# A change to a kernel

A Trainium2 kernel in raw Bass. Each change is traced through the code before it is run; then its result is given, and at the end why.

## The inputs

From the reference program:

~~~python
D_MODEL = 1024
BATCH = 1
SEQ = 512
DEPTH = 1
MIX_WIDTH = D_MODEL
N_MIXERS = 4
GROUP_WIDTH = MIX_WIDTH // N_MIXERS
HEADS_PER_GROUP = 4
HEAD_DIM = GROUP_WIDTH // HEADS_PER_GROUP
CONV_WIDTH = 31
MOBA_BLOCK = 256
MOBA_TOPK = 3
Q_CHUNK = 128
N_BUCKETS = 32
T5_MAX_DISTANCE = 128
POOL_WINDOWS = (2, 4, 8, 16)
N_POOL_GROUPS = len(POOL_WINDOWS)
POOL_GROUP_WIDTH = GROUP_WIDTH // N_POOL_GROUPS
SGU_CHUNK = 128
N_EXPERTS = 32
TOP_K = 4
D_FF = D_MODEL
SWIGLU_LIMIT = 7.0
SWIGLU_ALPHA = 1.702
EXPERT_BLOCK = 128
EPS = 1e-6
CONV_IN = 2 * GROUP_WIDTH
ATTN_IN = 3 * GROUP_WIDTH
POOL_IN = GROUP_WIDTH
SGU_IN = 2 * GROUP_WIDTH
CONV_OFF = 0
ATTN_OFF = CONV_OFF + CONV_IN
POOL_OFF = ATTN_OFF + ATTN_IN
SGU_OFF = POOL_OFF + POOL_IN
IN_WIDTH = SGU_OFF + SGU_IN
kernel_name = "hybrid_conv_moba_pool_sgu_moe"
_drawn_inputs = setup_inputs
def setup_inputs(seed: int = 0) -> dict:
    key = jax.random.key(seed)
    ks = jax.random.split(key, 28)
    f32 = jnp.float32
    def nrm(k, shape, scale):
        return jax.random.normal(k, shape, f32) * scale
    L, D, GW, H = DEPTH, D_MODEL, GROUP_WIDTH, HEADS_PER_GROUP
    return {
        'x': nrm(ks[0], (BATCH, SEQ, D), 1.0),
        'c': nrm(ks[1], (BATCH, D), 1.0),
        'w_mod': nrm(ks[2], (L, D, 6 * D), 0.5 * D ** -0.5),
        'b_mod': nrm(ks[3], (L, 6 * D), 0.02),
        'norm1_g': 1.0 + nrm(ks[4], (L, D), 0.05),
        'w_in': nrm(ks[5], (L, D, IN_WIDTH), D ** -0.5),
        'conv_w': nrm(ks[6], (L, CONV_WIDTH, GW), CONV_WIDTH ** -0.5),
        'conv_b': nrm(ks[7], (L, GW), 0.02),
        'conv_norm_g': 1.0 + nrm(ks[8], (L, GW), 0.05),
        'conv_norm_b': nrm(ks[9], (L, GW), 0.02),
        'rel_bias': nrm(ks[10], (N_BUCKETS, H), 0.3),
        'pool_w': nrm(ks[11], (L, N_POOL_GROUPS, POOL_GROUP_WIDTH, POOL_GROUP_WIDTH), POOL_GROUP_WIDTH ** -0.5),
        'pool_scale': 1.0 + nrm(ks[12], (L, GW), 0.05),
        'sgu_norm_g': 1.0 + nrm(ks[13], (L, GW), 0.05),
        'sgu_norm_b': nrm(ks[14], (L, GW), 0.02),
        'sgu_w': nrm(ks[15], (L, H, SGU_CHUNK, SGU_CHUNK), SGU_CHUNK ** -0.5),
        'sgu_b': 1.0 + nrm(ks[16], (L, H, SGU_CHUNK), 0.05),
        'mix_out_g': 1.0 + nrm(ks[17], (L, MIX_WIDTH), 0.05),
        'w_out': nrm(ks[18], (L, MIX_WIDTH, D), MIX_WIDTH ** -0.5),
        'norm2_g': 1.0 + nrm(ks[19], (L, D), 0.05),
        'router_w': nrm(ks[20], (L, D, N_EXPERTS), D ** -0.5),
        'router_b': nrm(ks[21], (L, N_EXPERTS), 0.01),
        'exp_w1': nrm(ks[22], (L, N_EXPERTS, D, 2 * D_FF), D ** -0.5),
        'exp_b1': nrm(ks[23], (L, N_EXPERTS, 2 * D_FF), 0.02),
        'exp_w2': nrm(ks[24], (L, N_EXPERTS, D_FF, D), D_FF ** -0.5),
        'exp_b2': nrm(ks[25], (L, N_EXPERTS, D), 0.02),
        'final_norm_g': 1.0 + nrm(ks[26], (D,), 0.05),
    }
def setup_inputs(seed=0):
    import zlib
    import numpy as np
    out = dict(_drawn_inputs(seed))
    spreads = {}
    factors = {'norm1_g': 2.842,
     'conv_b': 5.931,
     'conv_norm_g': 12.008,
     'conv_norm_b': 27.186,
     'pool_scale': 15.239,
     'sgu_norm_g': 31.628,
     'sgu_norm_b': 64.0,
     'sgu_b': 23.323,
     'mix_out_g': 3.122,
     'router_b': 22.847,
     'exp_b1': 8.0,
     'exp_b2': 23.769,
     'norm2_g': 2.673}
    for name, (base, spread) in spreads.items():
        noise = np.random.default_rng([zlib.crc32(name.encode()), seed]).standard_normal(out[name].shape)
        drawn = base * np.exp(spread * noise) if base else spread * noise
        out[name] = jnp.asarray(drawn.astype(out[name].dtype))
    for name, factor in factors.items():
        out[name] = (out[name] * factor).astype(out[name].dtype)
    return out
~~~

## The kernel

This version passes the check below. Parts that the changes do not touch are left out, as marked.

~~~python
import math
from contextlib import ExitStack
import numpy as np
import concourse.bass as bass
from concourse import mybir
ALU = mybir.AluOpType
# ... lines 7 to 12 stand in the diff
D, S = 1024, 512
NT = S // P
KC = D // P
GW, NH, HD = 256, 4, 64
TAPS = 31
PADT = TAPS - 1
NE, TOPK, DFF = 32, 4, 1024
LIM, ALPHA, EPS = 7.0, 1.702, 1e-6
MAXBLK = NE + S * TOPK // P
# ... lines 22 to 67 left out
def build(nc, a, consts_d, buckets_d, out_d):
    with ExitStack() as ctx:
        def sb(name, shape, dt=F32):
# ... lines 71 to 81 stand in the diff
        sguw_r = colsT[:, 5, :].rearrange("p (h j) -> p h j", h=NH)
        pc = sb("pc", [P, R_N + 2 * TAPS])
        taps = pc[:, R_N:R_N + 2 * TAPS]
        cond = sb("cond", [P, KC])
        mod = sb("mod", [P, 48])
        gs1 = sb("gs1", [P, KC])
        gs2 = sb("gs2", [P, KC])
        st = sb("st", [P, 160])
# ... lines 90 to 94 left out
        def view(kb, n):
            return arena[:, kb * 256:kb * 256 + n]
# ... lines 97 to 106 left out
        poolw = view(55, 2 * P).rearrange("p (c d) -> p c d", c=2)
        gate2 = view(56, D)
        bias_row = view(40, NDIST)[0:NH, :]
# ... lines 110 to 134 stand in the diff
        i8 = routing[:, 672:704].bitcast(U32).rearrange("p (t k) -> p t k", t=NT)
        i8f = routing[:, 704:736].rearrange("p (t k) -> p t k", t=NT)
        gk = routing[:, 736:752].rearrange("p (t k) -> p t k", t=NT)
        gsum = routing[:, 752:756]
        cnt = routing[:, 768:800]
# ... lines 140 to 150 stand in the diff
        cur_out = sb("cur_out", [P, 1], U32)
        cur_tok = sb("cur_tok", [P, 1], U32)
        cmp_be = view(0, MAXBLK * NE).rearrange("p (b e) -> p b e", b=MAXBLK)
        ps = ctx.enter_context(nc.psum_tensor("ps", [P, 8, 512], F32))
# ... lines 155 to 160 stand in the diff
        eps = cst[:, C_EPS:C_EPS + 1]
        def col(r):
            return pc[:, r:r + 1]
        l_cst, l_par, l_x, l_row, l_sgu = (sem("l_" + n) for n in ("cst", "par", "x", "row", "sgu"))
        l_w1 = [sem(f"l_w1_{k}") for k in range(KC)]
        l_w2 = [sem(f"l_w2_{c}") for c in range(4)]
        l_bt, l_x1, l_be, l_pw = (sem("l_" + n) for n in ("bt", "x1", "be", "pw"))
        l_fin = [sem(f"l_fin_{t}") for t in range(NT)]
        st_bias, st_h2, st_out = (sem("st_" + n) for n in ("bias", "h2", "out"))
        names = """e_act e_glu m_modA t_par c_par c_cond v_ss a_ss v_var a_sd v_xn t_bias c_bias v_mod0 m_mod0 c_mod t_hT a_hT
# ... lines 171 to 184 stand in the diff
        wout_r = a["w_out"].rearrange("l (c j p) n -> (l c) p j n", p=P, j=2)
        w1_r = a["exp_w1"].rearrange("l e (k p) n -> (l e) k p n", p=P)
        w2_r = a["exp_w2"].rearrange("l e (c p j) n -> (l e) c p (j n)", p=P, j=2)
        ys_r = ys_d.rearrange("(t p k) d -> t p (k d)", p=P, k=TOPK)
        out_r = out_d.rearrange("b (t p) d -> (b t) p d", p=P)
        N_PAR = 12
        def part(t):
            return slice(P * t, P * (t + 1))
# ... lines 193 to 199 left out
        def settle(eng):
            eng.wait_ge(s["v_tables"], 1)
        block = ctx.enter_context(nc.Block())
        @block.sync
        def _(sp):
# ... lines 205 to 222 left out
            for i in range(2 * KC):
# ... lines 224 to 228 left out
                else:
                    sp.dma_start(dst[:, 0, :], wmod_r[i - KC][:, 2, :]).then_inc(l_w2[i % 4], 16)
                    sp.dma_start(dst[:, 1, :], wmod_r[i - KC][:, 5, :]).then_inc(l_w2[i % 4], 16)
            for c in range(4):
                sp.wait_ge(s["g_added"], 2 * KC - 3 + c)
                sp.dma_start(w2_slots[:, c, :].rearrange("p (j n) -> p j n", j=2), wout_r[c]).then_inc(l_w2[c], 16)
            for k in range(KC):
                sp.wait_ge(s["p_proj"], NPROJ)
                sp.dma_start(w1_slots[:, k, :], w1_r[0, k]).then_inc(l_w1[k], 16)
# ... lines 238 to 257 stand in the diff
                    sp.dma_start(w2_slots[:, c, :], w2_r[e, c]).then_inc(l_w2[c], 16)
            ge0 = sp.value_load(bendi[0:1, 0:1], min_val=0, max_val=MAXBLK - 1)
            load_w1(1, ge0)
            with sp.Fori(2, NE) as e:
                ge_w1 = sp.value_load(bendi[0:1, bass.ds(e - 1, 1)], min_val=0, max_val=MAXBLK - 1)
                load_w1(e, ge_w1)
                ge_w2 = sp.value_load(bendi[0:1, bass.ds(e - 2, 1)], min_val=0, max_val=MAXBLK - 1)
                load_w2(e - 1, ge_w2)
# ... lines 266 to 280 stand in the diff
            for i, name in enumerate(("conv_norm_g", "conv_norm_b", "pool_scale", "sgu_norm_g", "sgu_norm_b")):
                pool.dma_start(lrows[:, i, :], a[name].to_broadcast([P, GW])).then_inc(l_row, 16)
            pool.dma_start(rb_sb[:], a["router_b"].to_broadcast([P, NE])).then_inc(l_row, 16)
# ... lines 284 to 299 left out
            for i in range(2 * KC):
# ... lines 301 to 303 left out
                if i % KC == 0:
                    nc.gpsimd.tensor_copy(acc12, w2_slots[:, i % 4, :]).then_inc(s["g_added"], 1)
                else:
                    pool.wait_ge(s["g_added"], i)
                    nc.gpsimd.tensor_tensor(acc12, acc12, w2_slots[:, i % 4, :], ALU.add).then_inc(s["g_added"], 1)
            pool.wait_ge(s["v_attO"], NA)
            pool.wait_ge(s["v_sguE"], 8)
# ... lines 311 to 316 stand in the diff
            pool.wait_ge(l_be, 96)
            nc.gpsimd.tensor_copy(b_bf, b_f32[0:96, :]).then_inc(s["g_bf"], 1)
            pool.wait_ge(s["g_bf"], 1)
            nc.gpsimd.tensor_tensor(b_f32[0:96, :], b_f32[0:96, :], b_bf, ALU.subtract).then_inc(s["g_bf"], 1)
            pool.wait_ge(s["g_bf"], 2)
            nc.gpsimd.tensor_copy(b_bf[32:64, :], b_f32[32:64, :]).then_inc(s["g_bf"], 1)
            nc.gpsimd.tensor_copy(b_bf[64:96, :], b_f32[64:96, :]).then_inc(s["g_bf"], 1)
            pool.wait_ge(s["g_bf"], 4)
            nc.gpsimd.tensor_tensor(b_f32[64:96, :], b_f32[64:96, :], b_bf[64:96, :], ALU.subtract).then_inc(s["g_bf"], 1)
            pool.wait_ge(s["g_bf"], 5)
            nc.gpsimd.tensor_copy(b_bf[64:96, :], b_f32[64:96, :]).then_inc(s["g_bf"], 1)
            def gather(g):
                pool.wait_ge(b_idx, g + 1)
                nc.gpsimd.tensor_copy(cur_tok[:], idx_tok[:, bass.ds(g, 1)]).then_inc(b_cur, 1)
                pool.wait_ge(b_cur, g + 1)
                pool.sem_inc(b_issued, 1)
                pool.indirect_dma_start(xg, None, h2_d, bass.IndirectOffsetOnAxis(ap=cur_tok[:], axis=0)).then_inc(b_gat, 16)
            def scatter(g):
                pool.wait_ge(b_yev, g + 2)
                nc.gpsimd.tensor_copy(cur_out[:], idx_out[:, bass.ds(g, 1)]).then_inc(b_curs, 1)
                pool.wait_ge(b_curs, g + 1)
                pool.sem_inc(b_issued, 1)
# ... lines 339 to 357 stand in the diff
            act.wait_ge(l_cst, 16)
            act.wait_ge(s["c_par"], 1)
            nc.scalar.activation(cond[:], pc[:, R_C:R_C + KC], ACT.Silu).then_inc(s["c_cond"], 1)
            act.wait_ge(l_x, 16)
            for t in range(NT):
                nc.scalar.activation(rows[:, t, :], x_sb[:, t, :], ACT.Square, accum_out=st[:, t:t + 1]).then_inc(s["a_ss"], 1)
            sq = [0]
# ... lines 365 to 373 left out
            for k in range(KC):
                act.wait_ge(s["t_hT"], k + 1)
                nc.scalar.activation(colsT[:, k, :], ps[:, k % 2, :], ACT.Identity, bias=mod[:, k:k + 1],
                                     scale=gs1[:, k:k + 1]).then_inc(s["a_hT"], 1)
            for i, (kind, n, _) in enumerate(PROJ):
# ... lines 379 to 390 left out
                if i >= 2:
                    c = i - 2
                    act.wait_ge(l_w2[c % 4], 16 * (c // 4 + 1) if c < KC else 32 * (c // 4))
                    nc.scalar.activation(w2_slots[:, c % 4, :], w2_slots[:, c % 4, :], ACT.Copy,
                                         scale=cond[:, c % KC:c % KC + 1]).then_inc(s["a_scaled"], 1)
# ... lines 396 to 399 left out
            def att_exp(i):
# ... lines 401 to 403 left out
                nc.scalar.activation(prob[:, i % 2, 0:n], prob[:, i % 2, 0:n], ACT.Exp, bias=st[:, 64 + i:65 + i],
                                     accum_out=st[:, 80 + i:81 + i]).then_inc(s["a_att"], 1)
# ... lines 406 to 420 left out
            for t in range(NT):
                for m in range(4):
                    nc.scalar.activation(sq_dump, rows[:, t, GW * m:GW * m + GW], ACT.Square,
                                         accum_out=st[:, 96 + 4 * t + m:97 + 4 * t + m]).then_inc(s["a_ss"], 1)
                    act.wait_ge(s["a_ss"], NT + 4 * t + m + 1)
            own_root(st[:, 112:128], st[:, 96:112], GW, NT + 16)
            for k in range(KC):
                act.wait_ge(s["t_mixT"], k + 1)
                nc.scalar.activation(colsT[:, k, :], ps[:, k % 2, :], ACT.Copy, scale=col(R_MIX + k)).then_inc(s["a_mixT"], 1)
            for t in range(NT):
                act.wait_ge(s["v_x1"], t + 1)
                nc.scalar.activation(rows[:, t, :], x1[:, t, :], ACT.Square, accum_out=st[:, 128 + t:129 + t]).then_inc(s["a_ss"], 1)
# ... lines 433 to 483 stand in the diff
        def _(dve):
            V = nc.vector
            chain = [0]
            def link(ins):
                chain[0] += 1
                ins.then_inc(s["v_chain"], 1)
                dve.wait_ge(s["v_chain"], chain[0])
# ... lines 491 to 535 left out
                V.tensor_copy(dst[q, 0:lag], src[q, 0:lag]).then_inc(s["v_chain"], 1)
# ... lines 537 to 625 left out
            for t in range(NT):
                r = rows[:, t, :].rearrange("p (m c) -> p m c", m=4)
                V.tensor_tensor(r, r, st[:, 112 + 4 * t:116 + 4 * t, None].to_broadcast([P, 4, GW]), ALU.mult).then_inc(s["v_mixed"], 1)
            for t in range(NT):
# ... lines 630 to 633 left out
                link(V.tensor_tensor(gated, po, gate1, ALU.mult))
                V.tensor_tensor(x1[:, t, :], x1[:, t, :], gated, ALU.add).then_inc(s["v_x1"], 1)
# ... lines 636 to 643 stand in the diff
            for t in range(NT):
                link(V.max(v8[:, t, :], lg[:, t, :]))
                link(V.max_index(i8[:, t, :], v8[:, t, :], lg[:, t, :]))
            link(V.tensor_copy(i8f, i8))
            V.tensor_tensor(gk, v8[:, :, 0:TOPK], v8[:, :, 0:1].to_broadcast([P, NT, TOPK]), ALU.subtract).then_inc(s["v_gexp"], 1)
# ... lines 649 to 674 left out
            for b in range(1, S // P):
                link(V.scalar_tensor_tensor(nblk, cnt, float(P * b), nblk, ALU.is_gt, ALU.add))
# ... lines 677 to 682 stand in the diff
                                 bstart[:, None, :].to_broadcast([P, NT, NE]), ALU.add))
            link(V.tensor_tensor(pos, pos, memb, ALU.mult))
            dve.wait_ge(s["g_bf"], 6)
# ... lines 686 to 692 left out
            last_b = dve.value_load(bendi[0:1, NE:NE + 1], min_val=0, max_val=MAXBLK - 2)
            def one_hot(g):
                e = dve.value_load(egi[0:1, bass.ds(g, 1)], min_val=0, max_val=NE - 1)
                dve.wait_ge(b_tab, g)
                for t in range(NT):
                    last = V.tensor_scalar(hot[:, t, :], slot_no, pos[:, t, bass.ds(e, 1)], None, ALU.is_equal)
                last.then_inc(b_hot, 1)
                dve.wait_ge(b_hot, g + 1)
                V.tensor_scalar(slot_no, slot_no, float(P), None, ALU.add).then_inc(b_chain, 1)
                dve.wait_ge(b_chain, g + 1)
            def table(g):
                dve.wait_ge(b_tab, g + 1)
                V.tensor_scalar(idx_out[:, bass.ds(g, 1)], ps[:, 6, 0:1], float(EMPTY), None, ALU.add)
                V.tensor_copy(idx_tok[:, bass.ds(g, 1)], ps[:, 6, 1:2])
                V.tensor_copy(gcol[:, bass.ds(g, 1)], ps[:, 6, 2:3]).then_inc(b_idx, 1)
# ... lines 708 to 761 stand in the diff
            def turn(bank, k, src, ev, done):
                for t in range(NT):
# ... lines 764 to 767 left out
            T.transpose(ps[:, 0, 0:R_N], parms[0:R_N, :], ident[0:R_N, 0:R_N]).then_inc(s["t_par"], 1)
            T.transpose(ps[:, 0, R_N:R_N + 2 * TAPS], taps_r, ident[0:2 * TAPS, 0:2 * TAPS]).then_inc(s["t_par"], 1)
# ... lines 770 to 880 left out
            last.then_inc(s["m_mod"], 1)
            pe.wait_ge(s["v_mixed"], NT)
            for k in range(KC):
                if k >= 2:
# ... lines 885 to 890 stand in the diff
                pe.wait_ge(l_w2[c], 112)
            for t in range(NT):
# ... lines 893 to 915 left out
            for t in range(NT):
                for j in range(t + 1):
                    T.matmul(ps[:, 3, NE * t:NE * t + NE], strict if j == t else ones, memb[:, j, :],
                             start=(j == 0), stop=(j == t))
# ... lines 920 to 999 stand in the diff
        "exp_w1", "exp_b1", "exp_w2", "exp_b2", "final_norm_g"]
# ... lines 1001 to 1017 left out
~~~

## The check

Each version is built for the chip and then run in the instruction-level simulator with its race detector on. The run must end, and the outputs must be finite and agree with the reference within bounds. A version can fail by a data race, a semaphore race, a deadlock, NaN or inf, wrong values, a read of memory that it has not written, or a refusal by the build. The simulator fills memory that was never written with NaN and refuses most reads of bytes that still belong to an earlier tile. The race detector takes semaphore waits and drains, with what follows from them, as order. Queue order serves between TensorE's matmuls and transposes, except in the row-tile case below; on another engine it does not order a compute instruction's write after an earlier compute instruction's read, whatever the distance. It also counts as data races, when nothing orders them, two engines on one PSUM bank and 32-partition quadrant, reads included; two matmuls from different row tiles of one tiling mode into one bank and quadrant; and two Pool instructions in which different Q7 cores both read or both write the same 16 partitions, the cores being counted from each operand's start partition. A wait on an engine's compute instruction covers its earlier compute instructions. Most reads of SBUF or PSUM bytes last written under another tensor's name are refused, padding included.

## Change 1, to the kernel above

~~~diff
--- before.py
+++ after.py
@@ -7,6 +7,7 @@
 ACT = mybir.ActivationFunctionType
 AX = mybir.AxisListType
 F32 = mybir.dt.float32
+F32R = mybir.dt.float32r
 BF16 = mybir.dt.bfloat16
 U32 = mybir.dt.uint32
 P = 128
@@ -71,11 +72,13 @@
             return ctx.enter_context(nc.sbuf_tensor(name, shape, dt))
         def sem(name):
             return ctx.enter_context(nc.semaphore(name))
-        w1_slots = sb("w1_slots", [P, KC, 2 * DFF])
-        w2_slots = sb("w2_slots", [P, 4, 2048])
+        hl_at = (nc.sbuf_base + 31) // 32 * 32
         rows = sb("rows", [P, NT, D])
         colsT = sb("colsT", [P, KC, S])
         arena = sb("arena", [P, 16384])
+        arena_at = hl_at + 32 * 1024
+        w1_slots = sb("w1_slots", [P, KC, 2 * DFF])
+        w2_slots = sb("w2_slots", [P, 4, 2048])
         cst = sb("cst", [P, C_N])
         parms, taps_r, sgub_r = colsT[:, 0, 0:P], colsT[0:2 * TAPS, 1, 0:P], colsT[0:NH, 2, 0:P]
         buckets = colsT[0:NBUCK + 1, 3:5, :].rearrange("p a s -> p (a s)")[:, 0:NDIST]
@@ -110,25 +113,32 @@
         dense = pT[:, 2:4, :].rearrange("p c s -> p (c s)")
         sqv = pT[:, 0:2, :].rearrange("p c s -> p (c s)")
         b_f32 = view(0, 3072)
-        b_bf = view(12, 1536).bitcast(BF16)[0:96, :]
+        gate2 = view(12, D)
         x1 = view(18, NT * D).rearrange("p (t c) -> p t c", t=NT)
-        gated = view(38, D)
-        sq_dump = view(42, GW)
-        g2row = view(46, D)
+        g2row = view(34, D)
+        gated = view(46, D)
         gate1 = view(50, D)
-        a_g, a_s, a_l = (view(4 * i, DFF) for i in range(3))
-        aT = view(34, D).rearrange("p (c s) -> p c s", c=KC)
-        xT = view(38, D).rearrange("p (c s) -> p c s", c=KC)
-        xg = view(42, D)
-        y_sb = view(46, D)
-        hot = view(50, NT * P).rearrange("p (t s) -> p t s", t=NT)
-        selA = view(52, P // 2).bitcast(BF16)
-        selB = arena[:, 52 * 256 + P // 2:52 * 256 + P].bitcast(BF16)
-        routing = view(60, 1024)
-        fin_g = rows[:, 0, :]
+        sq_dump = view(54, GW)
+        b_bf = view(57, 1536).bitcast(BF16)[0:96, :]
+        HI, LO = 0, 1
+        NRING = 3
+        w_ring = nc.alloc_sbuf_tensor_at("w_ring", [P, NRING, 2, 2048], F32R, offset=hl_at)
+        a_g, a_s, a_l = (view(16 + 4 * i, DFF) for i in range(3))
+        aT = nc.alloc_sbuf_tensor_at("aT", [P, 2, KC, P], F32R, offset=arena_at + 28 * 1024)
+        xT = nc.alloc_sbuf_tensor_at("xT", [P, 2, KC, P], F32R, offset=arena_at + 36 * 1024)
+        xg = view(44, D)
+        y_sb = view(48, D)
+        hot = view(52, NT * P).rearrange("p (t s) -> p t s", t=NT)
+        selA = view(54, P // 2).bitcast(BF16)
+        selB = arena[:, 54 * 256 + P // 2:54 * 256 + P].bitcast(BF16)
+        fin_x1 = w2_slots[:, :, 0:D]
+        fin_gate2 = w2_slots[:, 0, D:2 * D]
+        fin_g = w2_slots[:, 1, D:2 * D]
+        fin_sq = w2_slots[:, 2, D:2 * D]
+        routing = view(50, 1024)
         lg = routing[:, 0:NT * NE].rearrange("p (t e) -> p t e", t=NT)
         memb = routing[:, 128:256].rearrange("p (t e) -> p t e", t=NT)
-        pos = routing[:, 256:384].rearrange("p (t e) -> p t e", t=NT)
+        pos = view(63, 128).rearrange("p (t e) -> p t e", t=NT)
         eqk = routing[:, 384:512].rearrange("p (t e) -> p t e", t=NT)
         tmpk = routing[:, 512:640].rearrange("p (t e) -> p t e", t=NT)
         v8 = routing[:, 640:672].rearrange("p (t k) -> p t k", t=NT)
@@ -140,11 +150,11 @@
         nblk = routing[:, 800:832]
         bend = routing[:, 832:864]
         bstart = routing[:, 864:896]
-        slot_no = routing[:, 896:1024]
-        vtab = view(53, NT * NE * 4).rearrange("p (t e c) -> p t e c", t=NT, c=4)
+        slot_no = arena[:, 63 * 256 + 128:64 * 256]
+        vtab = view(55, NT * NE * 4).rearrange("p (t e c) -> p t e c", t=NT, c=4)
         egf = sb("egf", [P, MAXBLK])
         egi = sb("egi", [P, MAXBLK], U32)
-        bendi = sb("bendi", [P, NE + 1], U32)
+        bendi = sb("bendi", [P, NE + 2], U32)
         idx_out = sb("idx_out", [P, MAXBLK], U32)
         idx_tok = sb("idx_tok", [P, MAXBLK], U32)
         gcol = sb("gcol", [P, MAXBLK])
@@ -155,6 +165,8 @@
         bias_d = nc.dram_tensor("bias_scratch", [NH, NDIST], F32).ap()
         skew_d = nc.dram_tensor("skew_scratch", [NH, P, NDIST], F32).ap()
         h2_d = nc.dram_tensor("h2_scratch", [S, D], F32).ap()
+        x1_d = nc.dram_tensor("x1_scratch", [S, D], F32).ap()
+        g2_d = nc.dram_tensor("gate2_scratch", [1, D], F32).ap()
         ys_d = nc.dram_tensor("ys_scratch", [S * TOPK, D], F32).ap()
         ident = cst[:, C_ID:C_ID + P]
         ones = cst[:, C_ONES:C_ONES + P]
@@ -171,14 +183,16 @@
                    p_proj e_proj w1_free a_scaled g_added g_acc m_mod c_mod12 t_wmix c_wmix g_pw v_conv t_conv
                    v_convE v_poolT m_pool v_sgu m_sgu v_sguE s_att v_att a_att t_att a_attT o_att v_attO
                    v_cx a_silu v_mixed t_mixT a_mixT m_out v_x1 v_h2 t_h2T a_h2T m_lg v_gexp a_gexp v_memb m_rank
-                   v_tables g_bf v_chain v_conv_in""".split()
+                   v_tables g_bf v_chain t_rows2 credit""".split()
         s = {n: sem(n) for n in names}
-        (b_hot, b_tab, b_idx, b_gat, b_xps, b_xT, b_min, b_sig, b_hread, b_act, b_aps, b_aT, b_yev, b_sca,
+        h_w1, h_w2, d_w1, d_w2, p_w1, p_w2 = (sem(n) for n in ("h_w1", "h_w2", "d_w1", "d_w2", "p_w1", "p_w2"))
+        q_w1, q_w2 = sem("q_w1"), sem("q_w2")
+        st_x1, st_g2 = sem("st_x1"), sem("st_g2")
+        (b_hot, b_tab, b_idx, b_gat, b_xps, b_xH, b_xL, b_min, b_sig, b_hread, b_act, b_aps, b_aH, b_aL, b_yev, b_sca,
          b_selA, b_selB, b_chain, b_cur, b_curs, b_lin, b_issued) = (sem("b_" + n) for n in (
-             "hot", "tab", "idx", "gat", "xps", "xT", "min", "sig", "hread", "act", "aps", "aT", "yev",
+             "hot", "tab", "idx", "gat", "xps", "xH", "xL", "min", "sig", "hread", "act", "aps", "aH", "aL", "yev",
              "sca", "selA", "selB", "chain", "cur", "curs", "lin", "issued"))
-        w1_used, w2_used = sem("w1_used"), sem("w2_used")
-        f_sum, f_sq, f_sd, f_o = sem("f_sum"), sem("f_sq"), sem("f_sd"), sem("f_o")
+        f_ld, f_sum, f_sq, f_sd, f_o = (sem("f_" + n) for n in ("ld", "sum", "sq", "sd", "o"))
         x_rows = a["x"].rearrange("b (t p) d -> p (b t) d", p=P)
         wmod_r = a["w_mod"].rearrange("l (k p) (g n) -> (l k) p g n", p=P, g=6)
         win_r = a["w_in"].rearrange("l (k p) n -> (l k) p n", p=P)
@@ -238,20 +252,27 @@
             for t in range(NT):
                 sp.wait_ge(s["v_h2"], t + 1)
                 sp.dma_start(h2_d[part(t), :], rows[:, t, :]).then_inc(st_h2, 16)
+            for t in range(NT):
+                sp.dma_start(x1_d[part(t), :], x1[:, t, :]).then_inc(st_x1, 16)
+            sp.dma_start(g2_d, gate2[0:1, :]).then_inc(st_g2, 16)
             for c in range(4):
                 sp.wait_ge(s["m_out"], 2 * NT)
                 sp.dma_start(w2_slots[:, c, :], w2_r[0, c]).then_inc(l_w2[c], 16)
             sp.wait_ge(s["v_tables"], 1)
             def load_w1(e, ge):
                 for k in range(KC):
-                    sp.wait_ge(w1_used, ge * KC + (k + 1))
+                    sp.wait_ge(d_w1, ge * KC + (k + 1))
+                    settle(sp)
+                    sp.wait_ge(p_w1, ge * KC + (k + 1))
                     settle(sp)
                     sp.wait_ge(l_w1[k], 16 * (e + 2))
                     settle(sp)
                     sp.dma_start(w1_slots[:, k, :], w1_r[e, k]).then_inc(l_w1[k], 16)
             def load_w2(e, ge):
                 for c in range(4):
-                    sp.wait_ge(w2_used, ge * 4 + (c + 1))
+                    sp.wait_ge(d_w2, ge * 4 + (c + 1))
+                    settle(sp)
+                    sp.wait_ge(p_w2, ge * 4 + (c + 1))
                     settle(sp)
                     sp.wait_ge(l_w2[c], 16 * (e + 7))
                     settle(sp)
@@ -266,15 +287,25 @@
             ge_l = sp.value_load(bendi[0:1, NE - 2:NE - 1], min_val=0, max_val=MAXBLK - 1)
             load_w2(NE - 1, ge_l)
             last = sp.value_load(bendi[0:1, NE:NE + 1], min_val=0, max_val=MAXBLK - 2)
+            sp.wait_ge(d_w2, last * 4 + 8)
+            sp.wait_ge(p_w2, last * 4 + 8)
+            for c in range(4):
+                sp.wait_ge(l_w2[c], 16 * (NE + 7))
+            sp.wait_ge(st_x1, 16 * NT)
+            sp.wait_ge(st_g2, 16)
+            sp.dma_start(fin_x1, x1_d.rearrange("(t p) d -> p t d", p=P)).then_inc(f_ld, 16)
+            sp.dma_start(fin_gate2, g2_d.to_broadcast([P, D])).then_inc(f_ld, 16)
+            sp.dma_start(fin_g, a["final_norm_g"].rearrange("(l d) -> l d", l=1).to_broadcast([P, D])).then_inc(f_ld, 16)
             sp.wait_ge(b_sca, last * 16 + 16)
-            sp.wait_ge(w1_used, last * KC + 2 * KC)
+            sp.wait_ge(d_w1, last * KC + 2 * KC)
+            sp.wait_ge(p_w1, last * KC + 2 * KC)
             for k in range(KC):
                 sp.wait_ge(l_w1[k], 16 * (NE + 2))
             for t in range(NT):
                 sp.dma_start(w1_slots[:, 2 * t:2 * t + 2, :], ys_r[t].rearrange("p (a b) -> p a b", a=2)).then_inc(l_fin[t], 16)
             for t in range(NT):
                 sp.wait_ge(f_o, t + 1)
-                sp.dma_start(out_r[t], x1[:, t, :]).then_inc(st_out, 16)
+                sp.dma_start(out_r[t], fin_x1[:, t, :]).then_inc(st_out, 16)
             sp.wait_ge(st_out, 16 * NT)
         @block.gpsimd
         def _(pool):
@@ -311,6 +342,7 @@
             pool.dma_start(x1, x_rows).then_inc(l_x1, 16)
             pool.dma_start(gate1, a["b_mod"][:, 2 * D:3 * D].to_broadcast([P, D])).then_inc(l_x1, 16)
             pool.dma_start(g2row, a["b_mod"][:, 5 * D:6 * D].to_broadcast([P, D])).then_inc(l_x1, 16)
+            pool.wait_ge(s["m_mod"], 1)
             for j in range(3):
                 pool.dma_start(b_f32[32 * j:32 * j + 32, 0:2048], a["exp_b1"][0]).then_inc(l_be, 16)
                 pool.dma_start(b_f32[32 * j:32 * j + 32, 2048:3072], a["exp_b2"][0]).then_inc(l_be, 16)
@@ -339,19 +371,44 @@
                 pool.indirect_dma_start(ys_d, bass.IndirectOffsetOnAxis(ap=cur_out[:], axis=0), y_sb, None,
                                         bounds_check=S * TOPK - 1, oob_is_err=False).then_inc(b_sca, 16)
             pool.wait_ge(st_h2, 16 * NT)
-            pool.wait_ge(s["t_h2T"], KC)
-            pool.dma_start(fin_g, a["final_norm_g"].rearrange("(l d) -> l d", l=1).to_broadcast([P, D])).then_inc(l_x1, 16)
             pool.wait_ge(s["v_tables"], 1)
             last_b = pool.value_load(bendi[0:1, NE:NE + 1], min_val=0, max_val=MAXBLK - 2)
+            prev_b = pool.value_load(bendi[0:1, NE + 1:NE + 2], min_val=0, max_val=MAXBLK - 3)
+            Q = slice(1536, 2048)
+            def low_w1(g, k, off=0):
+                pool.wait_ge(h_w1, g * KC + (k + 1))
+                r = (k + off) % NRING
+                nc.gpsimd.tensor_tensor(w_ring[:, r, LO, Q], w1_slots[:, k, Q], w_ring[:, r, HI, Q].bitcast(F32),
+                                        ALU.subtract).then_inc(p_w1, 1)
+            def low_w2(g, c):
+                pool.wait_ge(h_w2, g * 4 + (c + 1))
+                r = (KC + c) % NRING
+                nc.gpsimd.tensor_tensor(w_ring[:, r, LO, Q], w2_slots[:, c, Q], w_ring[:, r, HI, Q].bitcast(F32),
+                                        ALU.subtract).then_inc(p_w2, 1)
+            def step(g, sca=True, w2=True, off=0):
+                for k in range(KC):
+                    low_w1(g, k, off)
+                    if k == 3 and sca:
+                        scatter(g - 2)
+                    if k == 5:
+                        gather(g + 1)
+                if w2:
+                    for c in range(4):
+                        low_w2(g - 1, c)
+                if sca:
+                    pool.wait_ge(b_sca, g * 16 - 16)
+                pool.wait_ge(b_gat, g * 16 + 32)
             gather(0)
+            pool.wait_ge(b_gat, 16)
             pool.wait_ge(b_xps, 1)
-            gather(1)
-            with pool.Fori(1, last_b + 1) as g:
-                pool.wait_ge(b_xps, g + 1)
-                pool.wait_ge(b_gat, g * 16 + 16)
-                gather(g + 1)
-                scatter(g - 1)
-                pool.wait_ge(b_sca, g * 16)
+            step(0, sca=False, w2=False, off=1)
+            step(1, sca=False)
+            with pool.Fori(2, last_b + 1) as g:
+                step(g)
+            scatter(prev_b)
+            for c in range(4):
+                low_w2(last_b, c)
+            pool.wait_ge(b_sca, last_b * 16)
             scatter(last_b)
         @block.scalar
         def _(act):
@@ -433,51 +490,83 @@
             own_root(st[:, 132:136], st[:, 128:132], D, 2 * NT + 16)
             for k in range(KC):
                 act.wait_ge(s["t_h2T"], k + 1)
-                nc.scalar.activation(colsT[:, k, :], ps[:, k % 2, :], ACT.Identity, bias=mod[:, 24 + k:25 + k],
-                                     scale=gs2[:, k:k + 1]).then_inc(s["a_h2T"], 1)
+                nc.scalar.activation(colsT[:, k, :], ps[:, k % 2, :], ACT.Copy).then_inc(s["a_h2T"], 1)
             act.wait_ge(s["v_gexp"], 1)
             nc.scalar.activation(gk[:], gk[:], ACT.Exp).then_inc(s["a_gexp"], 1)
             act.wait_ge(s["v_tables"], 1)
             last_b = act.value_load(bendi[0:1, NE:NE + 1], min_val=0, max_val=MAXBLK - 2)
-            def evac_xT(g):
+            prev_b = act.value_load(bendi[0:1, NE + 1:NE + 2], min_val=0, max_val=MAXBLK - 3)
+            def high_x(g):
                 act.wait_ge(b_xps, g + 1)
-                for k in range(KC):
-                    last = nc.scalar.activation(xT[:, k, :], ps[:, 6 + k // 4, P * (k % 4):P * (k % 4) + P], ACT.Identity,
-                                                bias=mod[:, 24 + k:25 + k], scale=gs2[:, k:k + 1])
-                last.then_inc(b_xT, 1)
-            def evac_aT(g):
-                act.wait_ge(b_aps, g + 1)
                 for j in range(2):
-                    last = nc.scalar.activation(aT[:, 4 * j:4 * j + 4, :], ps[:, 6 + j, :].rearrange("p (c q) -> p c q", c=4), ACT.Copy)
-                last.then_inc(b_aT, 1)
+                    last = nc.scalar.activation(xT[:, HI, 4 * j:4 * j + 4, :],
+                                                ps[:, 6 + j, :].rearrange("p (c q) -> p c q", c=4), ACT.Copy)
+                last.then_inc(b_xH, 1)
+            def high_a(n):
+                act.wait_ge(b_aps, n)
+                for j in range(2):
+                    last = nc.scalar.activation(aT[:, HI, 4 * j:4 * j + 4, :],
+                                                ps[:, 6 + j, :].rearrange("p (c q) -> p c q", c=4), ACT.Copy)
+                last.then_inc(b_aH, 1)
             def sigmoid(g):
                 for j in range(2):
                     act.wait_ge(b_min, g * 2 + (j + 1))
                     sl = slice(512 * j, 512 * j + 512)
                     nc.scalar.activation(a_s[:, sl], a_g[:, sl], ACT.Sigmoid, scale=ALPHA).then_inc(b_sig, 1)
-            def evac_y(g, wait_scatter):
-                act.wait_ge(w2_used, g * 4 + 8)
+            def evac_y(n, idx, wait_scatter=True):
+                act.wait_ge(q_w2, n * 4)
                 if wait_scatter:
-                    act.wait_ge(b_sca, g * 16)
+                    act.wait_ge(b_sca, n * 16 - 16)
                 nc.scalar.activation(y_sb.rearrange("p (j n) -> p j n", j=2), ps[:, 4:6, :], ACT.Copy,
-                                     scale=gcol[:, bass.ds(g, 1)]).then_inc(b_yev, 1)
-            evac_xT(0)
-            sigmoid(0)
-            evac_xT(1)
-            evac_aT(0)
-            sigmoid(1)
-            evac_xT(2)
-            evac_y(0, False)
+                                     scale=gcol[:, bass.ds(idx, 1)]).then_inc(b_yev, 1)
+            def high_w1(g, k, e, off=0):
+                act.wait_ge(l_w1[k], e * 16 + 48)
+                nc.scalar.activation(w_ring[:, (k + off) % NRING, HI, :], w1_slots[:, k, :], ACT.Copy).then_inc(h_w1, 1)
+            def high_w2(g, c, e):
+                act.wait_ge(l_w2[c], e * 16 + 128)
+                nc.scalar.activation(w_ring[:, (KC + c) % NRING, HI, :], w2_slots[:, c, :], ACT.Copy).then_inc(h_w2, 1)
+            def expert(g):
+                return act.value_load(egi[0:1, bass.ds(g, 1)], min_val=0, max_val=NE - 1)
+            def step(g, last_y=True, tail=True, off=0):
+                e = expert(g)
+                if tail:
+                    e_before = expert(g - 1)
+                for k in range(KC):
+                    if k >= 3:
+                        act.wait_ge(q_w1, g * KC + (k - 2))
+                    elif last_y:
+                        act.wait_ge(q_w2, g * 4 + (k - 6))
+                    elif tail:
+                        act.wait_ge(q_w1, 6 + k)
+                    high_w1(g, k, e, off)
+                    if k == 2 and last_y:
+                        evac_y(g - 1, g - 2, wait_scatter=not (isinstance(g, int) and g <= 2))
+                    if k == 7 and tail:
+                        high_a(g)
+                if tail:
+                    for c in range(4):
+                        if c < 3:
+                            act.wait_ge(q_w1, g * KC + (6 + c))
+                        else:
+                            act.wait_ge(q_w2, g * 4 - 3)
+                        high_w2(g - 1, c, e_before)
+                high_x(g + 1)
+                sigmoid(g)
+            high_x(0)
+            step(0, last_y=False, tail=False, off=1)
+            step(1, last_y=False)
             with act.Fori(2, last_b + 1) as g:
-                evac_aT(g - 1)
-                sigmoid(g)
-                evac_xT(g + 1)
-                evac_y(g - 1, True)
-            evac_aT(last_b)
-            evac_y(last_b, True)
+                step(g)
+            evac_y(last_b, prev_b)
+            high_a(last_b + 1)
+            e_last = expert(last_b)
+            for c in range(4):
+                act.wait_ge(q_w2, last_b * 4 + (1 if c == 3 else 0))
+                high_w2(last_b, c, e_last)
+            evac_y(last_b + 1, last_b)
             for t in range(NT):
                 act.wait_ge(f_sum, t + 1)
-                nc.scalar.activation(a_g, x1[:, t, :], ACT.Square, accum_out=st[:, t:t + 1]).then_inc(f_sq, 1)
+                nc.scalar.activation(fin_sq, fin_x1[:, t, :], ACT.Square, accum_out=st[:, t:t + 1]).then_inc(f_sq, 1)
                 act.wait_ge(f_sq, t + 1)
                 nc.scalar.activation(st[:, 4 + t:5 + t], st[:, t:t + 1], ACT.Sqrt, bias=eps, scale=1.0 / D).then_inc(f_sd, 1)
         @block.vector
@@ -636,8 +725,12 @@
                 dve.wait_ge(s["v_x1"], t + 1)
             dve.wait_ge(s["a_sd"], 5)
             link(V.reciprocal(st[:, 132:136], st[:, 132:136]))
-            for t in range(NT):
-                V.tensor_scalar(rows[:, t, :], x1[:, t, :], st[:, 132 + t:133 + t], None, ALU.mult).then_inc(s["v_h2"], 1)
+            dve.wait_ge(s["t_rows2"], 1)
+            for t in range(NT):
+                h2 = rows[:, t, :].rearrange("p (b n) -> p b n", b=2)
+                link(V.scalar_tensor_tensor(h2, x1[:, t, :].rearrange("p (b n) -> p b n", b=2), st[:, 132 + t:133 + t],
+                                            ps[:, 6:8, :], ALU.mult, ALU.mult))
+                V.tensor_tensor(h2, h2, ps[:, 0:2, :], ALU.add).then_inc(s["v_h2"], 1)
             dve.wait_ge(s["m_lg"], 1)
             link(V.tensor_tensor(lg, ps[:, 2, 0:NT * NE].rearrange("p (t e) -> p t e", t=NT),
                                  rb_sb[:, None, :].to_broadcast([P, NT, NE]), ALU.add))
@@ -677,6 +770,7 @@
             link(V.tensor_tensor_scan(bend, cst[:, C_ONES:C_ONES + NE], nblk, 0.0, ALU.mult, ALU.add))
             link(V.tensor_copy(bendi[:, 0:NE], bend))
             link(V.tensor_scalar(bendi[:, NE:NE + 1], bend[:, NE - 1:NE], 1.0, None, ALU.subtract))
+            link(V.tensor_scalar(bendi[:, NE + 1:NE + 2], bend[:, NE - 1:NE], 2.0, None, ALU.subtract))
             link(V.tensor_tensor(bstart, bend, nblk, ALU.subtract))
             link(V.tensor_scalar(bstart, bstart, float(P), 1.0, ALU.mult, ALU.add))
             link(V.tensor_tensor(pos, ps[:, 3, 0:NT * NE].rearrange("p (t e) -> p t e", t=NT),
@@ -708,54 +802,90 @@
             def select(dst, g, signal):
                 V.tensor_tensor(dst[0:96, :], cst[0:96, C_PM:C_PM + 1].to_broadcast([96, P]),
                                 egf[0:96, bass.ds(g, 1)].to_broadcast([96, P]), ALU.is_equal).then_inc(signal, 1)
-            def swiglu(g, first=False):
-                dve.wait_ge(w1_used, g * KC + 2 * KC)
+            def low_w1(g, k, off=0):
+                dve.wait_ge(h_w1, g * KC + (k + 1))
+                r = (k + off) % NRING
+                V.tensor_tensor(w_ring[:, r, LO, 0:1536], w1_slots[:, k, 0:1536], w_ring[:, r, HI, 0:1536].bitcast(F32),
+                                ALU.subtract).then_inc(d_w1, 1)
+            def low_w2(g, c):
+                dve.wait_ge(h_w2, g * 4 + (c + 1))
+                r = (KC + c) % NRING
+                V.tensor_tensor(w_ring[:, r, LO, 0:1536], w2_slots[:, c, 0:1536], w_ring[:, r, HI, 0:1536].bitcast(F32),
+                                ALU.subtract).then_inc(d_w2, 1)
+            def low_x(g):
+                dve.wait_ge(b_xH, g + 1)
+                V.tensor_tensor(xT[:, LO, :, :].rearrange("p c q -> p (c q)"), ps[:, 6:8, :].rearrange("p b n -> p (b n)"),
+                                xT[:, HI, :, :].bitcast(F32).rearrange("p c q -> p (c q)"), ALU.subtract).then_inc(b_xL, 1)
+            def low_a(n):
+                dve.wait_ge(b_aH, n)
+                V.tensor_tensor(aT[:, LO, :, :].rearrange("p c q -> p (c q)"), ps[:, 6:8, :].rearrange("p b n -> p (b n)"),
+                                aT[:, HI, :, :].bitcast(F32).rearrange("p c q -> p (c q)"), ALU.subtract).then_inc(b_aL, 1)
+            def clamp_glu(g):
+                dve.wait_ge(q_w1, g * KC + KC)
+                for j in range(2):
+                    V.tensor_scalar(a_g[:, 512 * j:512 * j + 512], ps[:, j, :], LIM, None, ALU.min).then_inc(b_min, 1)
+            def clamp_lin(g, first=False):
                 if not first:
                     dve.wait_ge(b_aps, g)
-                for j in range(2):
-                    sl = slice(512 * j, 512 * j + 512)
-                    V.tensor_scalar(a_g[:, sl], ps[:, j, :], LIM, None, ALU.min).then_inc(b_min, 1)
                 V.tensor_scalar(a_l.rearrange("p (b n) -> p b n", b=2), ps[:, 2:4, :], LIM, -LIM, ALU.min, ALU.max).then_inc(b_hread, 1)
-                dve.wait_ge(b_hread, g + 1)
-                dve.wait_ge(b_min, g * 2 + 2)
-                dve.wait_ge(b_sig, g * 2 + 1)
-                for j in range(2):
-                    sl = slice(512 * j, 512 * j + 512)
-                    V.scalar_tensor_tensor(a_l[:, sl], a_l[:, sl], 1.0, a_g[:, sl], ALU.add, ALU.mult).then_inc(b_lin, 1)
-                for j in range(2):
-                    sl = slice(512 * j, 512 * j + 512)
-                    dve.wait_ge(b_sig, g * 2 + (j + 1))
-                    dve.wait_ge(b_lin, g * 2 + (j + 1))
-                    V.tensor_tensor(a_l[:, sl], a_l[:, sl], a_s[:, sl], ALU.mult).then_inc(b_act, 1)
+            def swiglu(n):
+                dve.wait_ge(b_hread, n)
+                dve.wait_ge(b_min, n * 2)
+                V.scalar_tensor_tensor(a_l, a_l, 1.0, a_g, ALU.add, ALU.mult).then_inc(b_lin, 1)
+                dve.wait_ge(b_sig, n * 2)
+                dve.wait_ge(b_lin, n)
+                V.tensor_tensor(a_l, a_l, a_s, ALU.mult).then_inc(b_act, 1)
+            def step(g, tail=True, off=0):
+                for k in range(KC):
+                    low_w1(g, k, off)
+                    if k == 0:
+                        one_hot(g + 1)
+                    if k == 2 and tail:
+                        swiglu(g)
+                        if not (isinstance(g, int) and g < 2):
+                            dve.wait_ge(q_w2, g * 4 - 4)
+                        select(selB, g - 1, b_selB)
+                    if k == 4:
+                        table(g + 1)
+                    if k == 7 and tail:
+                        low_a(g)
+                if tail:
+                    for c in range(3):
+                        low_w2(g - 1, c)
+                clamp_glu(g)
+                if tail:
+                    low_w2(g - 1, 3)
+                clamp_lin(g, first=not tail)
+                low_x(g + 1)
+                select(selA, g + 1, b_selA)
             one_hot(0)
             table(0)
             select(selA, 0, b_selA)
-            one_hot(1)
-            table(1)
-            swiglu(0, first=True)
-            dve.wait_ge(w1_used, 2 * KC)
-            select(selA, 1, b_selA)
-            select(selB, 0, b_selB)
-            with dve.Fori(1, last_b + 1) as g:
-                one_hot(g + 1)
-                table(g + 1)
-                swiglu(g)
-                dve.wait_ge(w1_used, g * KC + 2 * KC)
-                select(selA, g + 1, b_selA)
-                dve.wait_ge(w2_used, g * 4 + 4)
-                select(selB, g, b_selB)
+            low_x(0)
+            dve.wait_ge(st_x1, 16 * NT)
+            step(0, tail=False, off=1)
+            step(1)
+            with dve.Fori(2, last_b + 1) as g:
+                step(g)
+            swiglu(last_b + 1)
+            dve.wait_ge(q_w2, last_b * 4)
+            select(selB, last_b, b_selB)
+            low_a(last_b + 1)
+            for c in range(4):
+                low_w2(last_b, c)
             for t in range(NT):
                 dve.wait_ge(l_fin[t], 16)
+                if t == 0:
+                    dve.wait_ge(f_ld, 48)
                 y4 = w1_slots[:, 2 * t:2 * t + 2, :].rearrange("p a (b n) -> p a b n", b=2)
                 link(V.tensor_tensor(y4[:, 0, :, :], y4[:, 0, :, :], y4[:, 1, :, :], ALU.add))
                 link(V.tensor_tensor(y4[:, 0, 0, :], y4[:, 0, 0, :], y4[:, 0, 1, :], ALU.add))
-                link(V.tensor_tensor(y4[:, 0, 0, :], y4[:, 0, 0, :], gate2, ALU.mult))
-                V.tensor_tensor(x1[:, t, :], x1[:, t, :], y4[:, 0, 0, :], ALU.add).then_inc(f_sum, 1)
-            dve.wait_ge(l_x1, 64)
+                link(V.tensor_tensor(y4[:, 0, 0, :], y4[:, 0, 0, :], fin_gate2, ALU.mult))
+                V.tensor_tensor(fin_x1[:, t, :], fin_x1[:, t, :], y4[:, 0, 0, :], ALU.add).then_inc(f_sum, 1)
             for t in range(NT):
                 dve.wait_ge(f_sd, t + 1)
                 link(V.reciprocal(st[:, 8 + t:9 + t], st[:, 4 + t:5 + t]))
-                V.scalar_tensor_tensor(x1[:, t, :], x1[:, t, :], st[:, 8 + t:9 + t], fin_g, ALU.mult, ALU.mult).then_inc(f_o, 1)
+                V.scalar_tensor_tensor(fin_x1[:, t, :], fin_x1[:, t, :], st[:, 8 + t:9 + t], fin_g, ALU.mult, ALU.mult).then_inc(f_o, 1)
         @block.tensor
         def _(pe):
             T = nc.tensor
@@ -885,6 +1015,10 @@
                     pe.wait_ge(s["a_mixT"], k - 1)
                 turn(k % 2, k, rows, None, s["t_mixT"])
             pe.wait_ge(s["a_mixT"], KC)
+            for k in range(KC):
+                for b, c in ((6, gs2[:, k:k + 1]), (0, mod[:, 24 + k:25 + k])):
+                    last = T.matmul(ps[:, b + k // 4, part(k % 4)], c.to_broadcast([P, P]), ident, start=True, stop=True)
+            last.then_inc(s["t_rows2"], 1)
             pe.wait_ge(s["c_mod12"], 3)
             pe.wait_ge(s["v_attO"], NA)
             for c in range(4):
@@ -920,80 +1054,97 @@
             for t in range(NT):
                 last = T.matmul(ps[:, 3, 128:128 + NE], ones, memb[:, t, :], start=(t == 0), stop=(t == NT - 1))
             last.then_inc(s["m_rank"], 1)
-            pe.nop().then_inc(w1_used, KC)
-            pe.nop().then_inc(w2_used, 4)
+            for used in (d_w1, p_w1):
+                pe.nop().then_inc(used, KC)
+            for used in (d_w2, p_w2):
+                pe.nop().then_inc(used, 4)
             pe.nop().then_inc(b_yev, 1)
             pe.wait_ge(s["v_tables"], 1)
             last_b = pe.value_load(bendi[0:1, NE:NE + 1], min_val=0, max_val=MAXBLK - 2)
             def expert(g):
                 return pe.value_load(egi[0:1, bass.ds(g, 1)], min_val=0, max_val=NE - 1)
-            def table(g):
+            def table(g, first=False):
                 e = expert(g)
                 pe.wait_ge(b_hot, g + 1)
-                pe.wait_ge(b_xT, g)
+                if not first:
+                    pe.wait_ge(b_xL, g)
                 for t in range(NT):
                     last = T.matmul(ps[:, 6, 0:4], hot[:, t, :], vtab[:, t, bass.ds(e, 1), :].rearrange("p e c -> p (e c)"),
                                     start=(t == 0), stop=(t == NT - 1))
                 last.then_inc(b_tab, 1)
-            def turn_rows(g, first=False):
+            def turn_rows(g):
                 pe.wait_ge(b_gat, g * 16 + 16)
                 pe.wait_ge(b_idx, g + 1)
-                if not first:
-                    pe.wait_ge(b_aT, g - 1)
                 for k in range(KC):
                     last = T.transpose(ps[:, 6 + k // 4, part(k % 4)], xg[:, P * k:P * k + P], ident)
                 last.then_inc(b_xps, 1)
-            def turn_act(g):
-                pe.wait_ge(b_act, g * 2 + 2)
+            def turn_act(n):
+                pe.wait_ge(b_act, n)
                 for i in range(KC):
                     last = T.transpose(ps[:, 6 + i // 4, part(i % 4)],
                                        a_l.rearrange("p (c q j) -> p c j q", c=4, j=2)[:, i // 2, i % 2, :], ident)
                 last.then_inc(b_aps, 1)
-            def up(g, e, first=False):
+            def up(g, tail=True, off=0):
                 pe.wait_ge(b_selA, g + 1)
-                pe.wait_ge(b_xT, g + 1)
-                if not first:
+                pe.wait_ge(b_xL, g + 1)
+                if tail:
                     pe.wait_ge(b_hread, g)
                 for n in range(4):
                     T.matmul(ps[:, n, :], selA[0:96, :], b_bf[:, 512 * n:512 * n + 512], start=True, stop=False)
                 for k in range(KC):
-                    pe.wait_ge(l_w1[k], e * 16 + 48)
+                    r = (k + off) % NRING
+                    pe.wait_ge(h_w1, g * KC + (k + 1))
+                    for x in (HI, LO):
+                        for n in range(4):
+                            T.matmul(ps[:, n, :], xT[:, x, k, :], w_ring[:, r, HI, 512 * n:512 * n + 512], start=False, stop=False)
+                    pe.wait_ge(d_w1, g * KC + (KC + k + 1))
                     for n in range(4):
-                        last = T.matmul(ps[:, n, :], xT[:, k, :], w1_slots[:, k, 512 * n:512 * n + 512],
+                        if n == 3:
+                            pe.wait_ge(p_w1, g * KC + (KC + k + 1))
+                        last = T.matmul(ps[:, n, :], xT[:, HI, k, :], w_ring[:, r, LO, 512 * n:512 * n + 512],
                                         start=False, stop=(k == KC - 1))
-                    last.then_inc(w1_used, 1)
-                    if k == 1:
+                    last.then_inc(q_w1, 1)
+                    if k == 0:
                         table(g + 1)
-                    if k == 4 and not first:
+                    if k == 4 and tail:
                         pe.wait_ge(b_idx, g + 2)
-                        turn_act(g - 1)
-            def down(g, e, first=False):
-                pe.wait_ge(b_selB, g + 1)
-                pe.wait_ge(b_aT, g + 1)
+                        turn_act(g)
+            def down(n, first=False):
+                pe.wait_ge(b_selB, n)
+                pe.wait_ge(b_aL, n)
                 if not first:
-                    pe.wait_ge(b_yev, g + 1)
-                for n in range(2):
-                    T.matmul(ps[:, 4 + n, :], selB[0:96, :], b_bf[:, 2048 + 512 * n:2560 + 512 * n], start=True, stop=False)
+                    pe.wait_ge(b_yev, n)
+                for j in range(2):
+                    T.matmul(ps[:, 4 + j, :], selB[0:96, :], b_bf[:, 2048 + 512 * j:2560 + 512 * j], start=True, stop=False)
                 for c in range(4):
-                    pe.wait_ge(l_w2[c], e * 16 + 128)
-                    for j in range(2):
-                        for n in range(2):
-                            last = T.matmul(ps[:, 4 + n, :], aT[:, 2 * c + j, :],
-                                            w2_slots[:, c, 1024 * j + 512 * n:1024 * j + 512 * n + 512],
-                                            start=False, stop=(c == 3 and j == 1))
-                    last.then_inc(w2_used, 1)
+                    r = (KC + c) % NRING
+                    pe.wait_ge(h_w2, n * 4 + (c - 3))
+                    for x, w in ((HI, HI), (LO, HI), (HI, LO)):
+                        if w == LO:
+                            pe.wait_ge(d_w2, n * 4 + (c + 1))
+                        for j in range(2):
+                            for h in range(2):
+                                if w == LO and j == 1 and h == 1:
+                                    pe.wait_ge(p_w2, n * 4 + (c + 1))
+                                at = 1024 * j + 512 * h
+                                last = T.matmul(ps[:, 4 + h, :], aT[:, x, 2 * c + j, :], w_ring[:, r, w, at:at + 512],
+                                                start=False, stop=(c == 3 and w == LO and j == 1))
+                    last.then_inc(q_w2, 1)
             pe.wait_ge(s["g_bf"], 6)
-            table(0)
-            turn_rows(0, first=True)
-            up(0, expert(0), first=True)
-            turn_rows(1, first=True)
-            with pe.Fori(1, last_b + 1) as g:
-                up(g, expert(g))
+            table(0, first=True)
+            turn_rows(0)
+            up(0, tail=False, off=1)
+            turn_rows(1)
+            up(1)
+            turn_rows(2)
+            down(1, first=True)
+            with pe.Fori(2, last_b + 1) as g:
+                up(g)
                 turn_rows(g + 1)
-                down(g - 1, expert(g - 1))
-            pe.wait_ge(b_xT, last_b + 2)
-            turn_act(last_b)
-            down(last_b, expert(last_b))
+                down(g)
+            pe.wait_ge(b_xL, last_b + 2)
+            turn_act(last_b + 1)
+            down(last_b + 1)
 _OUTS = [((1, S, D), "float32")]
 _INS = ["x", "c", "w_mod", "b_mod", "norm1_g", "w_in", "conv_w", "conv_b", "conv_norm_g", "conv_norm_b", "rel_bias", "pool_w",
         "pool_scale", "sgu_norm_g", "sgu_norm_b", "sgu_w", "sgu_b", "mix_out_g", "w_out", "norm2_g", "router_w", "router_b",
~~~

### Trace

1. The diff, in order.
 - F32R is added, and rows, colsT and arena are allocated first, from hl_at.
 - Arena views move: gate2 to 12, x1 stays at 18, g2row 34, gated 46, gate1 50, b_bf 57, routing 50, vtab 55, pos and slot_no 63.
 - New tensors at fixed offsets: w_ring at hl_at, aT at arena+28 KiB, xT at arena+36 KiB. The fin_* views lie in w2_slots.
 - bendi gains a column. DRAM scratch x1_d and g2_d appear, with semaphores h_/d_/p_/q_ w1 and w2, st_x1, st_g2, b_xH/b_xL, b_aH/b_aL and f_ld.
 - SP stores x1 and gate2, waits on two credits per weight chunk, and reloads the final operands.
 - Pool waits on m_mod, computes columns 1536:2048 of the low parts, and has its gather/scatter loop rewritten.
 - ACT copies high parts into the ring. DVE applies gs2/mod from PSUM banks 6, 7, 0, 1 and computes low parts 0:1536.
 - PE builds the rows2 broadcast and does three products per chunk.

2. Bytes of the overlay. rows is 4·1024·4 = 16 KiB, colsT 8·512·4 = 16 KiB, arena 64 KiB. One ring slot is 2·2048·4 = 16 KiB. Slot 0 is therefore rows, slot 1 colsT, slot 2 arena 0..16 KiB, with slot 2 HI at 0..8 and LO at 8..16. a_g starts at 16, so the ring ends exactly there. aT is 28..36, xT 36..44, xg 44..48, y_sb 48..52, hot 52..54, selA/selB 54..55, vtab 55..57, b_bf 57..63, pos and slot_no in 63..64. Block-loop tensors do not overlap one another. The old buffers beneath them need checking.

3. Ring rotation. Step 0 uses off=1: slots 1,2,0,1,2,0,1,2. Step 1 uses 0,1,2,0,1,2,0,1, and its w2 chunks use (8+c)%3 = 2,0,1,2. Step 2 begins at 0 again. Twelve chunks is a multiple of three, so the sequence stays cyclic in the Fori. For reuse, k=3 waits q_w1 ≥ 8g+1, the chunk three before. At g=1, k=0,1,2 wait q_w1 ≥ 6,7,8. The last chunk of step 0 in slot 0 is its k=5, the sixth, and q_w1 ≥ 6 covers it. Closed.

4. Credits. `pe.nop().then_inc(used, KC)` puts 8 in d_w1 and p_w1; block b chunk k then raises each to 8+8b+k+1. PE waits `g * KC + (KC + k + 1)`, which matches. SP's `ge * KC + (k + 1)` with ge blocks finished is the last block's chunk k: 8+8(ge-1)+k+1. Two engines increment d_w1, but DVE's first follows b_xH, which follows b_xps from turn_rows(0), issued by PE after the nops; Pool's first follows h_w1 on the same path. No mixing.

5. Who still holds rows and colsT when the ring first writes them? Slot 0 is first written at g=0, k=2. The h2 stores read rows; Pool waits `st_h2, 16 * NT` before the gather, PE waits b_gat, and ACT waits b_xps. That orders the stores before the copy. colsT was read by the router matmuls, which precede m_lg and v_tables. Both close.

6. Slot 2 first written at g=0, k=1. HI covers b_f32 at 0..8 KiB and cmp_be at 0..6 KiB. Pool's b_f32 work ends at g_bf 6, for which DVE waits before the tables; where v_tables is incremented is left out, but the block loop waits for it. HI raises nothing further.

7. LO of slot 2: DVE writes `w_ring[:, r, LO, 0:1536]` with r=(1+1)%3=2, that is arena bytes 8192..14336, and Pool writes 14336..16384. gate2 is view(12, D): bytes 12288..16384. Its last reader is `sp.dma_start(g2_d, gate2[0:1, :]).then_inc(st_g2, 16)`, which reads partition 0 of exactly those bytes. What makes DVE and Pool wait for that read?
 - DVE waits `dve.wait_ge(st_x1, 16 * NT)` before step(0). That counts the four x1 stores, issued before the gate2 store, on another semaphore.
 - st_g2 is a name new in this diff, so unchanged left-out lines cannot wait on it. Its only wait is `sp.wait_ge(st_g2, 16)` on SP, after the expert loads.
 - h_w1 for k=1 comes from ACT, which waits l_w1[1] ≥ 48 (a load issued earlier, behind p_proj) and b_xps. b_xps goes back to the gather and st_h2, both concerning DMAs issued before the gate2 store.
 - Nor does issue order on SP help: the Trainium skill's DMA page says completion is not FIFO per issuing engine and that the completion semaphore is the order a kernel has.

 So the DMA's read of partition 0, 12288..16384, and DVE's write to 12288..14336 are unordered. Pool's write of the remaining 2 KiB is also unordered.

8. x1 for contrast: 18..34 KiB, overwritten by a_g, a_s, a_l and aT. DVE's first write to a_g follows the st_x1 wait; ACT's a_s follows b_min; aT follows a_l. The x1 stores are protected, which confirms that only the gate2 store lacks its wait.

9. rows2. PE writes banks 6, 7, 0, 1 and DVE reads them for four t, raising v_h2 after each. The h2 transposes then use ps banks 0 and 1; their v_h2 wait is in left-out lines, so whether they start before t=3 has read bank 0 cannot be settled here. It is not counted.

10. Operands. Pool's new subtractions touch SBUF only. low_x and low_a read one PSUM and one SBUF input, which the PSUM page allows. aT and xT are written under their own names before PE reads them. bendi[NE+1] is written by DVE before v_tables. No refusal shows.

11. The end. SP waits d_w2 and p_w2 ≥ 4·last+8, which is the final block's last chunk, before reloading fin_x1, fin_gate2 and fin_g; DVE waits f_ld 48 for all three loads. This place holds.

12. Weighing. The credits, ring turns and final loads hold. The gate2 store into g2_d is overlaid by slot 2's low part with no wait on st_g2 in DVE or Pool. The missing edge exists on every schedule, so the race detector should report it before values matter. The forecast is a data race on arena bytes 12..16 KiB.

Verdict before the run: it fails with a data race (chance of passing: 7 in 100).

### Result

The version failed with a data race.

~~~text
RaceCondition: Single-core race (core 0)
WRITE(w_ring_49) without proper synchronization with prior op READ(arena) that updates st_g2 to 16, but this WRITE only waited on st_g2 >= 0. The prior op is SDMA packets on HWDGE queue of SP (qSPDynamicHW) engines 0 (#74 on engine 0).
Prior Instruction I-165 :  SP DMACopy out=[dt.float32@gate2_scratch_set:[[1024, 1], [1, 1024]]] in=[dt.float32@arena_set+3072:[[16384, 1], [1, 1024]]] queue=qSPDynamicHW mode=Copy oob_is_err=True cce_op=AluOpType.bypass single_packet=False ant_dge_precooked=True  update:S[st_g2]+=16
Current Instruction I-694 :  PL TensorTensor wait:S[h_w1]>=2 out=[dt.float32r@w_ring_49_set+11776:[[12288, 128], [1, 512]]] in=[dt.float32@w1_slots_set+3584:[[16384, 128], [1, 512]], dt.float32@w_ring_49_set+9728:[[12288, 128], [1, 512]]] op=AluOpType.subtract  update:S[p_w1]++1
~~~

## Why change 1 failed

Another version passed the same check. Against the failing version:

~~~diff
--- before.py
+++ after.py
@@ -516,7 +516,7 @@
             def evac_y(n, idx, wait_scatter=True):
                 act.wait_ge(q_w2, n * 4)
                 if wait_scatter:
-                    act.wait_ge(b_sca, n * 16 - 16)
+                    act.wait_ge(b_sca, idx * 16)
                 nc.scalar.activation(y_sb.rearrange("p (j n) -> p j n", j=2), ps[:, 4:6, :], ACT.Copy,
                                      scale=gcol[:, bass.ds(idx, 1)]).then_inc(b_yev, 1)
             def high_w1(g, k, e, off=0):
@@ -552,6 +552,8 @@
                         high_w2(g - 1, c, e_before)
                 high_x(g + 1)
                 sigmoid(g)
+            act.wait_ge(st_h2, 16 * NT)
+            act.wait_ge(st_g2, 16)
             high_x(0)
             step(0, last_y=False, tail=False, off=1)
             step(1, last_y=False)
@@ -561,7 +563,10 @@
             high_a(last_b + 1)
             e_last = expert(last_b)
             for c in range(4):
-                act.wait_ge(q_w2, last_b * 4 + (1 if c == 3 else 0))
+                if c == 3:
+                    act.wait_ge(q_w2, last_b * 4 + 1)
+                else:
+                    act.wait_ge(q_w1, last_b * KC + (6 + c))
                 high_w2(last_b, c, e_last)
             evac_y(last_b + 1, last_b)
             for t in range(NT):
@@ -1072,9 +1077,11 @@
                     last = T.matmul(ps[:, 6, 0:4], hot[:, t, :], vtab[:, t, bass.ds(e, 1), :].rearrange("p e c -> p (e c)"),
                                     start=(t == 0), stop=(t == NT - 1))
                 last.then_inc(b_tab, 1)
-            def turn_rows(g):
+            def turn_rows(g, turned=True):
                 pe.wait_ge(b_gat, g * 16 + 16)
                 pe.wait_ge(b_idx, g + 1)
+                if turned:
+                    pe.wait_ge(b_aL, g - 1)
                 for k in range(KC):
                     last = T.transpose(ps[:, 6 + k // 4, part(k % 4)], xg[:, P * k:P * k + P], ident)
                 last.then_inc(b_xps, 1)
@@ -1132,9 +1139,9 @@
                     last.then_inc(q_w2, 1)
             pe.wait_ge(s["g_bf"], 6)
             table(0, first=True)
-            turn_rows(0)
+            turn_rows(0, turned=False)
             up(0, tail=False, off=1)
-            turn_rows(1)
+            turn_rows(1, turned=False)
             up(1)
             turn_rows(2)
             down(1, first=True)
~~~

The message pairs the SP store I-165 with Pool's I-694. `sp.dma_start(g2_d, gate2[0:1, :]).then_inc(st_g2, 16)` reads arena elements 3072 to 4095 of partition 0, bytes 12288 to 16383. I-694 waits `S[h_w1]>=2`, so it is `low_w1(0, 1)`: slot (1+1)%3 = 2, LO, columns 1536:2048. Its printed offset 11776 = 8192 + 2048 + 1536 elements is byte 47104 from `hl_at`. The arena starts 32768 bytes in, so the write begins at arena byte 14336, inside gate2.

The printed order behind `h_w1` never includes `st_g2`, whose one wait stands on SP after the expert loads; hence "only waited on st_g2 >= 0". DVE's LO write to bytes 8192 to 14335 lies on the store's first 2 KiB and lacks the wait too; the message does not name that pair.

The repair's `act.wait_ge(st_g2, 16)` before `high_x(0)` puts every `h_w1` increment after the store's completion, and Pool and DVE both wait on `h_w1`. That is a cure. The deciding rule is the DMA page's: the completion semaphore is the order a kernel has, here between a DMA's read and a compute engine's write. A chip could be harmed too, since `fin_gate2` is reloaded from `g2_d`; whether the write would in fact overtake the store there is not run.

The trace in hindsight. Step 7 decided it: the same bytes, the same Pool write and the missing `st_g2` wait that the message prints. Two of its phrases fail. "both concerning DMAs issued before the gate2 store": true of the h2 stores, but the gather is Pool's own DMA, issued after Pool's `v_tables` wait, and no printed line puts it before that store. "l_w1[1] ≥ 48" is the value for expert 0; the line waits `e * 16 + 48` with `e` read from `egi`. Neither changes the finding.

The result settles that no left-out wait covered the Pool pair. Steps 5, 6, 9 and 10 lean on left-out lines. The trace missed that `turn_rows(2)` waits only `b_gat` and `b_idx` before overwriting banks 6 and 7, which `low_a(1)` reads; not run.

To carry over. When a change lays a new buffer over one that a DMA store still reads, look for a wait on that store's own completion semaphore ahead of each engine's first write; a wait on an earlier store from the same queue does not count.
